# A change to a kernel

A Trainium2 kernel in raw Bass. Each change is traced through the code before it is run; then its result is given, and at the end why.

## The inputs

From the reference program:

~~~python
D_MODEL = 1024
BATCH = 1
SEQ = 256
DEPTH = 1
HEAD_DIM = 64
N_HEADS = D_MODEL // HEAD_DIM
N_FOX_HEADS = N_HEADS // 2
N_SB_HEADS = N_HEADS - N_FOX_HEADS
FOX_WIDTH = N_FOX_HEADS * HEAD_DIM
SB_WIDTH = N_SB_HEADS * HEAD_DIM
MIX_WIDTH = FOX_WIDTH + SB_WIDTH
IN_COLS = 3 * FOX_WIDTH + N_FOX_HEADS + 3 * SB_WIDTH
D_FF = ((8 * D_MODEL // 3 + 127) // 128) * 128
CONV_WIDTH = 3
BLOCK_Q = 128
EPS = 1e-6
DEPTH_2 = 2
N_MIXERS = 2
N_HEADS_2 = 8
HEAD_DIM_2 = D_MODEL // N_HEADS_2
ATTN_WIDTH = N_HEADS_2 * HEAD_DIM_2
BLOCK = 256
TOPK_BLOCKS = 3
QUERY_CHUNK = 32
D_FF_2 = int(math.ceil((8 * D_MODEL / 3) / 256) * 256)
N_ATTN_LAYERS = (DEPTH_2 + 1) // 2
N_CONV_LAYERS = DEPTH_2 // 2
_drawn_inputs = setup_inputs
def setup_inputs(seed=0):
    out = dict(first_inputs(seed))
    for name, value in second_inputs(seed + 1).items():
        if name != "x":
            out[name + "_2"] = value
    return out
def setup_inputs(seed=0):
    import zlib
    import numpy as np
    out = dict(_drawn_inputs(seed))
    spreads = {}
    factors = {'conv_b': 4.444, 'norm_mix_2': 4.657, 'norm_ffn_2': 6.76, 'q_gain_2': 8.0, 'k_gain_2': 8.0}
    for name, (base, spread) in spreads.items():
        noise = np.random.default_rng([zlib.crc32(name.encode()), seed]).standard_normal(out[name].shape)
        drawn = base * np.exp(spread * noise) if base else spread * noise
        out[name] = __import__('jax').numpy.asarray(drawn.astype(out[name].dtype))
    for name, factor in factors.items():
        out[name] = (out[name] * factor).astype(out[name].dtype)
    return out
~~~

## The kernel

This version passes the check below. Parts that the changes do not touch are left out, as marked.

~~~python
from contextlib import ExitStack
import concourse.bass as bass
from concourse import mybir
F32 = mybir.dt.float32
F32R = mybir.dt.float32r
ACT = mybir.ActivationFunctionType
ALU = mybir.AluOpType
AX = mybir.AxisListType
P = 128
T = 256
D = 1024
KT = D // P
FF = 2816
FT = FF // P
CW = 256
UNIT = 4 * CW
# ... lines 17 to 19 left out
IN1, OUT1, UP1, DOWN1 = 0, 12, 16, 38
QKV, OUT2, UP2, DOWN2 = 49, 61, 65, 87
IN3, OUT3, UP3, DOWN3, CHUNKS = 98, 110, 114, 136, 147
RAW = 4
SPLIT = 4
PAIRS = FF // CW
ADA = 24
ADA_W = 2048
V_ATTN, V_FOX, V_SB, V_FFN, V_FINAL, V_MIX2, V_FFN2 = 0, 8, 12, 16, 24, 32, 48
# ... lines 29 to 39 left out
VALUES1 = [(3, 1), (4, 0), (4, 1), (5, 0), (6, 1), (7, 0), (7, 1), (8, 0),
           (9, 0), (9, 1), (10, 0), (10, 1), (12, 0), (12, 1), (13, 0), (13, 0)]
SCORES2 = [(3, 0), (4, 0), (5, 0), (6, 0), (8, 0), (9, 0), (11, 0), (11, 1)]
PROBS2 = [(4, 0), (5, 0), (6, 0), (7, 0), (9, 0), (10, 0), (11, 1), (12, 1)]
VALUES2 = [(5, 0), (6, 0), (8, 0), (8, 1), (11, 0), (11, 1), (12, 1), (13, 1)]
# ... lines 45 to 50 stand in the diff
def at(const, step, i):
    return const if i is None else i * step + const
def heads_at(plan, c, h):
    return [head for head, slot in enumerate(plan) if slot == (c, h)]
def cols(const, step, i, size):
    return slice(const, const + size) if i is None else bass.ds(i * step + const, size)
def model_kernel(nc, x, attn_norm_g, w_in, forget_bias, fox_out_g, sb_out_g, w_out, ffn_norm_g, w_up,
# ... lines 58 to 60 left out
    with ctx:
        def sb(name, shape, dt=F32, stack=ctx):
            return stack.enter_context(nc.sbuf_tensor(name, shape, dt))
        def sem(name):
            return ctx.enter_context(nc.semaphore(name))
        w_raw = sb("w_raw", [P, RAW, 2 * UNIT])
        w_hi = sb("w_hi", [P, SPLIT, UNIT], F32R)
        w_lo = sb("w_lo", [P, SPLIT, UNIT], F32R)
        res = sb("res", [P, KT, T])
        act_hi = sb("act_hi", [P, KT, T], F32R)
        act_lo = sb("act_lo", [P, KT, T], F32R)
# ... lines 72 to 74 left out
        mod = sb("mod", [P, 2, 6 * KT])
        gain2 = sb("gain2", [P, 4, KT])
        silu_c = sb("silu_c", [P, KT])
        silu_e = sb("silu_e", [P, KT])
# ... lines 79 to 87 left out
        before = sb("before", [P, 2, P])
# ... lines 89 to 92 left out
        wf_raw = sb("wf_raw", [P, KT, 8])
        wf_hi = sb("wf_hi", [P, KT, 8], F32R)
        wf_lo = sb("wf_lo", [P, KT, 8], F32R)
# ... lines 96 to 101 left out
        phase = ExitStack()
        scr = sb("scr", [P, KT, T], stack=phase)
# ... lines 104 to 111 left out
        phase = ExitStack()
# ... lines 113 to 129 left out
        phase = ExitStack()
        hid_hi = sb("hid_hi", [P, FT, T], F32R, stack=phase)
        hid_lo = sb("hid_lo", [P, FT, T], F32R, stack=phase)
        conv = sb("conv", [P, 4, T], stack=phase)
        gated = sb("gated", [P, 2, T], stack=phase)
# ... lines 135 to 144 stand in the diff
        prob2_t = sb("prob2_t", [P, 2, 3 * P], stack=phase)
        h_sq = sb("h_sq", [P, 2 * T], stack=phase)
        h_a = sb("h_a", [P, 2 * T], stack=phase)
        h_y = sb("h_y", [P, 2 * T], stack=phase)
        h_t = sb("h_t", [P, 2 * T], stack=phase)
        phase.close()
        cgate, short, bprod = q2[:, 0:2, :], q2[:, 2:4, :], q2[:, 4:6, :]
        cu = q2[:, 6:8, :]
        bank = [ctx.enter_context(nc.psum_tensor(f"bank{n}", [P, 512], F32)) for n in range(8)]
        w_landed = [sem(f"w_landed{n}") for n in range(RAW)]
# ... lines 155 to 160 stand in the diff
        ada_zero = sem("ada_zero")
        ada_red = sem("ada_red")
        mod_done = sem("mod_done")
        x_landed = sem("x_landed")
        g_landed = sem("g_landed")
# ... lines 166 to 174 left out
        res_ready = sem("res_ready")
        sq_ready = sem("sq_ready")
# ... lines 177 to 222 left out
        hid_lo_r = sem("hid_lo_r")
# ... lines 224 to 249 left out
        def unit(buf, u):
            return buf[:, u % SPLIT, :]
        def raw_half(c, h):
            return w_raw[:, c % RAW, h * UNIT:(h + 1) * UNIT]
        def vcol(tile, n, step=0, i=None):
            return vec[:, tile, cols(n, step, i, 1)]
        order1 = [(kind, base + CW * g) for q, k, v in ((("fq", 0), ("fk", 512), ("fv", 1024)),
# ... lines 257 to 259 left out
        for n, c in enumerate(QK_AT):
            order2[c] = (("k", D), ("q", 0))[n % 2][0], (D, 0)[n % 2] + CW * (n // 2)
        for n, c in enumerate(V_AT):
            order2[c] = "v", 2 * D + CW * n
        order3 = [(kind, base + CW * g) for g in range(4) for kind, base in (("c", D), ("u", 2 * D), ("b", 0))]
        def rows(a, k=None):
            a = a if k is None else a[:, k, :]
            return a.rearrange("a (k p) -> (a k) p", p=P)
        vectors = [(0, V_FOX, rows(fox_out_g)), (0, V_SB, rows(sb_out_g)),
                   (0, V_FFN, rows(ffn_norm_g)), (0, V_FINAL, final_norm_g.rearrange("(k p) -> k p", p=P)),
                   (0, V_MIX2, rows(norm_mix_2)), (0, V_FFN2, rows(norm_ffn_2)), (0, V_QG, q_gain_2),
                   (0, V_KG, k_gain_2), (0, V_C, rows(c_2)), (3, 0, rows(b_ada_2)),
                   (V_CONVB[0], V_CONVB[1], rows(conv_b))]
        vectors += [(0, V_CONV2 + KT * k, rows(conv_w_2, k)) for k in range(3)]
        vectors += [(*V_TAP[k], rows(conv_w, k)) for k in range(3)]
        block = ctx.enter_context(nc.Block())
        @block.sync
        def _(sp):
            def wide(w):
                return w.rearrange("(k p) n -> p k n", p=P)
            def load(c, src, i=None):
                if c >= RAW:
                    sp.wait_ge(lo_ready, at(2 * (c - RAW) + 2, 8, i))
                dst = w_raw[:, c % RAW, :].rearrange("p (k n) -> p k n", n=src.shape[2])
                sp.dma_start(dst, src).then_inc(w_landed[c % RAW], 16)
            def load_gated(c0, w, straight):
                def pair(c, p, i):
                    for n in range(2):
                        load(c + n, w[:, :, cols(n * FF + CW * p, 2 * CW, i, CW)], i)
                for p in range(straight):
                    pair(c0 + 2 * p, p, None)
                with sp.Fori(0, (PAIRS - straight) // 2) as i:
                    for j in range(2):
                        pair(c0 + 2 * (straight + j), straight + j, i)
            def load_out(c0, w):
# ... lines 295 to 305 stand in the diff
            w = wide(w_in[0])
            for n, (_, col) in enumerate(order1):
                load(IN1 + n, w[:, :, col:col + CW])
                if n == 1:
                    for tile, row, src in vectors:
                        sp.dma_start(v_in[row:row + src.shape[0], tile, :], src).then_inc(v_landed, 16)
            load_out(OUT1, wide(w_out[0]))
            load_gated(UP1, wide(w_up[0]), 1)
            load_down(DOWN1, wide(w_down[0]))
            w = wide(w_qkv_2[0])
            for n, (_, col) in enumerate(order2):
                load(QKV + n, w[:, :, col:col + CW])
            load_out(OUT2, wide(w_o_2[0]))
            load_gated(UP2, wide(w_gate_up_2[0]), 3)
            load_down(DOWN2, wide(w_down_2[0]))
            w = wide(w_in_2[0])
            for n, (_, col) in enumerate(order3):
                load(IN3 + n, w[:, :, col:col + CW])
            load_out(OUT3, wide(w_out_2[0]))
            load_gated(UP3, wide(w_gate_up_2[1]), 1)
            load_down(DOWN3, wide(w_down_2[1]))
# ... lines 327 to 331 left out
        def _(pool):
# ... lines 333 to 351 left out
            for l in range(2):
                for s in range(3):
                    def fetch(j, i=None):
                        pool.dma_start(ada_raw[:, j, :], w_ada_2[l][cols(j * P, 2 * P, i, P), s * ADA_W:(s + 1) * ADA_W]
# ... lines 356 to 378 left out
        def _(act):
            def split(c, i=None):
                act.wait_ge(w_landed[c % RAW], at(16 * (c // RAW + 1), 16, i))
                for h in range(2):
                    split_unit(c, h, i)
            def split_unit(c, h, i=None):
                u = 2 * c + h
                if h == 0:
                    act.wait_ge(w_landed[c % RAW], at(16 * (c // RAW + 1), 16, i))
                if u >= SPLIT:
                    act.wait_ge(unit_done, at(u - SPLIT + 1, 8, i))
                act.activation(unit(w_hi, u), raw_half(c, h), ACT.Copy).then_inc(hi_ready, 1)
            def squares(n, version):
                for j in range(4):
                    act.wait_ge(res_ready, 4 * version + j + 1)
                    act.activation(scr[:, 2 * j:2 * j + 2, :], res[:, 2 * j:2 * j + 2, :],
                                   ACT.Square).then_inc(sq_ready, 1)
            def norm(n, m=None, shift=None, late=None):
                if late is not None:
                    split_unit(*late)
                act.wait_ge(na_ready, n + 1)
                act.activation(n_y[:], n_a[:], ACT.Ln, scale=-2.0).then_inc(ln_ready, 1)
                act.wait_ge(ln_ready, n + 1)
                act.activation(n_y[:], n_y[:], ACT.Exp, scale=-0.5).then_inc(y_ready, 1)
                if n in (1, 4, 6):
                    act.preload_act_table_set(SILU_SET)
                if m is None:
                    return
                for j in range(4):
                    act.wait_ge(hx_ready, 8 * m + 2 * j + 2)
                    if shift is None:
                        act.activation(act_hi[:, 2 * j:2 * j + 2, :], scr[:, 2 * j:2 * j + 2, :],
                                       ACT.Copy).then_inc(h_hi, 2)
                    else:
                        for k in (2 * j, 2 * j + 1):
                            act.activation(act_hi[:, k, :], scr[:, k, :], ACT.Identity,
                                           bias=shift(k)).then_inc(h_hi, 1)
            def gated_pair(c, pair, p, i, convolve):
                gate, val = bank[2 * (p % 2)], bank[2 * (p % 2) + 1]
                act.wait_ge(unit_done, at(2 * c + 4, 8, i))
                if convolve:
                    for q in range(4):
                        src = (gate, val)[q // 2][:, (q % 2) * T:(q % 2 + 1) * T]
                        f = (q // 2) * FT + 2 * p + q % 2
                        act.activation(conv[:, q, :], src, ACT.Identity, bias=vcol(2, 44 + f, 4, i),
                                       scale=vcol(2, f, 4, i)).then_inc(cv_lin, 1)
# ... lines 425 to 430 left out
                act.activation(hid_hi[:, cols(2 * p, 4, i, 2), :], hidden[:], ACT.Copy).then_inc(hid_hi_r, 1)
            def gated_layer(c0, pair0, straight, convolve):
                def step(c, pair, p, i):
                    split(c + 2, i)
                    split(c + 3, i)
                    gated_pair(c, pair, p, i, convolve)
                for p in range(straight):
                    step(c0 + 2 * p, pair0 + p, p, None)
                with act.Fori(0, (PAIRS - straight) // 2) as i:
                    for j in range(2):
                        p = straight + j
                        step(c0 + 2 * p, pair0 + p, p, i)
            def down_layer(c0):
                act.preload_act_table_set(LOG_EXP_SET)
                def rows(d, i=None):
# ... lines 446 to 461 stand in the diff
            squares(0, 0)
            act.wait_ge(f_landed, 32)
            act.activation(wf_hi[:], wf_raw[:], ACT.Copy).then_inc(wf_ready, 1)
            split_unit(0, 0)
            norm(0, 0, late=(0, 1))
            split(1)
            act.wait_ge(vec_ready, 4)
            act.activation(silu_e[:], vec[:, 0, V_C:V_C + KT], ACT.Exp, scale=-1.0).then_inc(silu_r, 1)
# ... lines 470 to 515 left out
            def forget_move(group):
                for n in range(4 * group, 4 * group + 4):
                    row, src = 64 * (1 - n % 2), slice(n % 2 * T, (n % 2 + 1) * T)
# ... lines 519 to 534 left out
            def output_hi(g):
                for j in (2 * g, 2 * g + 1):
                    act.wait_ge(ot_turned, j + 1)
                    for k in (2 * j, 2 * j + 1):
                        dst = fox_hi[:, k, :] if g == 0 else act_hi[:, k, :]
                        ins = act.activation(dst, bank[2 + j][:, (k % 2) * T:(k % 2 + 1) * T], ACT.Copy,
                                             scale=vcol(0, V_FOX + k))
                    ins.then_inc(ot1_hi, 1)
            for c in range(14):
                for h in range(2):
# ... lines 545 to 550 left out
                    split_unit(c + 2, h)
# ... lines 552 to 557 left out
                        output_rms(0)
                    if (c, h) == (10, 1):
                        output_hi(0)
            output_squares(1)
            output_rms(1)
# ... lines 563 to 577 stand in the diff
                if n:
                    act.wait_ge(qk_ss, n)
                act.activation(h_sq[:], src, ACT.Square)
                dst = (k2, q2)[n % 2][:, 2 * (n // 2):2 * (n // 2) + 2, :]
                act.activation(dst, src.rearrange("p (t n) -> p t n", n=T), ACT.Copy).then_inc(qk_sq, 1)
# ... lines 583 to 603 left out
            for c in range(15):
                for h in range(2):
                    split_unit(QKV + c + 2, h)
                    if h == 0 and c - 1 in QK_AT:
                        head_rms(QK_AT.index(c - 1))
# ... lines 609 to 621 stand in the diff
                if c % 3 == 1:
                    act.wait_ge(cu_ready, g + 1)
                    for t in range(2):
                        act.activation(short[:, t, :], cu[:, t, :], ACT.Identity, bias=0.0,
                                       scale=vcol(0, V_CONV2 + 2 * KT + 2 * g + t)).then_inc(sc_lin, 1)
                if c % 3 == 2:
                    act.wait_ge(sc_out, g + 1)
# ... lines 629 to 637 stand in the diff
                act.wait_ge(out_turned, 2 * t + 1)
                act.activation(o_sb[:, t, 0:512], bank[2 * t][:, :], ACT.Copy).then_inc(out_ready[t], 1)
        @block.vector
        def _(dve):
            seq = [0]
# ... lines 643 to 646 left out
            def split_unit(c, h, i=None):
                u = 2 * c + h
                dve.wait_ge(hi_ready, at(u + 1, 8, i))
                dve.tensor_tensor(unit(w_lo, u), raw_half(c, h), unit(w_hi, u).bitcast(F32),
                                  ALU.subtract).then_inc(lo_ready, 1)
            def split(c, i=None):
                for h in range(2):
                    split_unit(c, h, i)
            def ada(n, i=None):
                s, k = n % ADA // 8, n % 8
                if n % 8 == 0 or i is not None:
# ... lines 658 to 661 left out
                dve.scalar_tensor_tensor(ada_acc[:, s, :], ada_raw[:, n % 2, :], silu_c[:, cols(k, ada_step[0], i, 1)],
                                         ada_acc[:, s, :], ALU.mult, ALU.add).then_inc(ada_used, 1)
            ada_step = [4]
            def norm(n, gain, shift=None, version=None, late=None):
                dve.wait_ge(ss_ready, n + 1)
                dve.tensor_scalar(n_a[:], bank[SUM_BANK[n]][:, 0:T], -0.5 / D, -0.5 * EPS, ALU.mult,
                                  ALU.add).then_inc(na_ready, 1)
                if late is not None:
                    split_unit(*late)
                dve.wait_ge(y_ready, n + 1)
                link(dve.tensor_tensor(n_t[:], n_y[:], n_y[:], ALU.mult))
                link(dve.tensor_tensor(n_t[:], n_t[:], n_a[:], ALU.mult))
                link(dve.scalar_tensor_tensor(rstd[:], n_t[:], 1.5, n_y[:], ALU.add, ALU.mult))
                def part(k):
                    dst = scr if version is None else res
                    ins = dve.scalar_tensor_tensor(dst[:, k, :], res[:, k, :], gain(k), rstd[:], ALU.mult, ALU.mult)
                    if version is None:
                        ins.then_inc(hx_ready, 1)
                    elif k % 2:
                        ins.then_inc(res_ready, 1)
                def rest(j):
                    dve.wait_ge(h_hi, 8 * hn[0] + 2 * j + 2)
                    pair = slice(2 * j, 2 * j + 2)
                    if shift is None:
                        dve.tensor_tensor(act_lo[:, pair, :], scr[:, pair, :], act_hi[:, pair, :].bitcast(F32),
                                          ALU.subtract).then_inc(h_lo, 1)
                    else:
                        for k in (2 * j, 2 * j + 1):
                            ins = dve.scalar_tensor_tensor(act_lo[:, k, :], scr[:, k, :], shift(k),
                                                           act_hi[:, k, :].bitcast(F32), ALU.add, ALU.subtract)
                        ins.then_inc(h_lo, 1)
                for j in range(4):
                    part(2 * j)
                    part(2 * j + 1)
                    if version is None and j:
                        rest(j - 1)
                if version is None:
                    rest(3)
                    hn[0] += 1
# ... lines 701 to 711 stand in the diff
                if gate is None:
                    link(dve.tensor_tensor(res[:, pair, :], src[:].rearrange("p (t n) -> p t n", n=T), res[:, pair, :],
                                           ALU.add))
                else:
                    for t in range(2):
# ... lines 717 to 721 left out
            def gated_pair(c, pair, p, i, convolve):
                gate, val = bank[2 * (p % 2)], bank[2 * (p % 2) + 1]
                if convolve:
                    for half, (src, done) in enumerate(((gate, gate_conv), (val, val_conv))):
                        dve.wait_ge(cv_lin, at(4 * pair + 2 * half + 2, 8, i))
                        for tap in (1, 0):
                            lag = 2 - tap
                            for q in (2 * half, 2 * half + 1):
# ... lines 730 to 733 left out
                                ins = dve.scalar_tensor_tensor(conv[:, q, lag:T], src[:, (q % 2) * T:(q % 2 + 1) * T - lag],
                                                               vcol(tile, base + f, 4, i), conv[:, q, lag:T],
# ... lines 736 to 744 left out
                if pair or i is not None:
                    dve.wait_ge(hid_lo_r, at(pair, 2, i))
                dve.tensor_tensor(hidden[:], value, gated[:], ALU.mult).then_inc(prod_ready, 1)
                dve.wait_ge(hid_hi_r, at(pair + 1, 2, i))
                kt = cols(2 * p, 4, i, 2)
                dve.tensor_tensor(hid_lo[:, kt, :], hidden[:], hid_hi[:, kt, :].bitcast(F32),
                                  ALU.subtract).then_inc(hid_lo_r, 1)
            def gated_layer(c0, pair0, straight, convolve, ada0=None):
                def step(c, pair, p, i, j=None):
                    split(c + 2, i)
                    split(c + 3, i)
                    if ada0 is not None and i is not None:
                        ada(ada0 + j, i)
                    gated_pair(c, pair, p, i, convolve)
                for p in range(straight):
                    step(c0 + 2 * p, pair0 + p, p, None)
                ada_step[0] = 2
                with dve.Fori(0, (PAIRS - straight) // 2) as i:
                    for j in range(2):
                        p = straight + j
                        step(c0 + 2 * p, pair0 + p, p, i, j)
                ada_step[0] = 4
            def down_layer(c0, ada0, gate):
                def rows(d, i=None):
# ... lines 769 to 787 stand in the diff
                dve.wait_ge(ada_red, piece + 1)
                link(dve.tensor_tensor(mod[:, l, first:last + 1], bank[7][:, first:last + 1],
                                       vec[:, 3, 6 * KT * l + first:6 * KT * l + last + 1], ALU.add))
                dve.sem_inc(mod_done, 1)
                for n, (sc, g) in enumerate(((SC_M, V_MIX2), (SC_F, V_FFN2))):
                    if first <= sc <= last:
                        link(dve.scalar_tensor_tensor(gain2[:, 2 * l + n, :], mod[:, l, sc:sc + KT], 1.0,
                                                      vec[:, 0, g + KT * l:g + KT * (l + 1)], ALU.add, ALU.mult))
# ... lines 796 to 800 left out
            dve.tensor_copy(vec[:, 0, 0:KT], bank[4][:, 0:KT]).then_inc(g_ready, 1)
            dve.wait_ge(wf_ready, 1)
            dve.tensor_tensor(wf_lo[:], wf_raw[:], wf_hi[:].bitcast(F32), ALU.subtract).then_inc(wf_ready, 1)
            split_unit(0, 0)
            dve.wait_ge(res_ready, 4)
            dve.wait_ge(g_ready, 1)
            norm(0, lambda k: vcol(0, V_ATTN + k), late=(0, 1))
            split(1)
            for n in range(4):
                first = KT if n == 0 else 0
# ... lines 811 to 818 left out
            link(dve.tensor_tensor(silu_c[:], vec[:, 0, V_C:V_C + KT], silu_e[:], ALU.mult))
            def place(c):
# ... lines 821 to 823 left out
                dve.wait_ge(unit_done, 2 * c + 2)
                if kind[1] == "v":
                    base = CW * (c // 3)
                    dve.tensor_copy(v_tok[:, :, base:base + CW], src).then_inc(proj_free, 1)
                elif kind == "sq":
                    dve.tensor_scalar(q_sb[:, 2 * g:2 * g + 2, :], src, 0.125, None, ALU.mult).then_inc(proj_free, 1)
                else:
# ... lines 831 to 833 left out
                    for half in range(2):
                        rows = slice(64 * half, 64 * half + 64)
                        ins = dve.tensor_scalar(pad[rows, 4 * g + half:4 * g + 4:2, :], src[rows], scale, None, ALU.mult)
# ... lines 837 to 900 left out
            def output_lo(g):
                for j in (2 * g, 2 * g + 1):
                    dve.wait_ge(ot1_hi, j + 1)
                    for k in (2 * j, 2 * j + 1):
                        hi, lo = (fox_hi, fox_lo) if g == 0 else (act_hi, act_lo)
                        ins = dve.scalar_tensor_tensor(lo[:, k, :], bank[2 + j][:, (k % 2) * T:(k % 2 + 1) * T],
                                                       vcol(0, V_FOX + k), hi[:, k, :].bitcast(F32), ALU.mult, ALU.subtract)
                    ins.then_inc(ot1_lo, 1)
            EARLY = ((1, 1), (11, 1))
            for c in range(14):
                for h in range(2):
# ... lines 912 to 927 left out
                    split_unit(c + 2, h)
# ... lines 929 to 938 left out
                    if (c, h) in ADA_AT1:
                        ada(ADA_AT1.index((c, h)))
            output_mean(1)
            output_norm(1)
            output_lo(1)
# ... lines 944 to 956 stand in the diff
                a, src = (h_a[:], bank[7][:]) if n % 2 == 0 else (q_rms[:, 0, :], bank[7][:, 0:4])
                dve.tensor_scalar(a, src, -0.5 / P, -0.5 * EPS, ALU.mult, ALU.add).then_inc(qk_a, 1)
            def head_norm(n):
                dve.wait_ge(qk_y, n + 1)
                a, y, t = (h_a[:], h_y[:], h_t[:]) if n % 2 == 0 else (q_rms[:, 0, :], q_rms[:, 1, :], q_rms[:, 2, :])
# ... lines 962 to 966 left out
                else:
                    link(dve.scalar_tensor_tensor(t, t, 1.5, y, ALU.add, ALU.mult))
                    dst = k2[:, 2 * (n // 2):2 * (n // 2) + 2, :]
                    dve.scalar_tensor_tensor(dst, dst, qk_gain[:], t.rearrange("p (t n) -> p t n", n=T),
# ... lines 971 to 993 left out
            for c in range(14):
                for h in range(2):
                    split_unit(QKV + c + 2, h)
                    if h == 0 and c - 1 in QK_AT:
                        head_mean(QK_AT.index(c - 1))
                    if h == 1 and c in V_AT:
                        n = V_AT.index(c)
                        dve.wait_ge(unit_done, 2 * (QKV + c) + 2)
                        dve.tensor_copy(v2[:, :, CW * n:CW * (n + 1)], bank[c % 2][:].rearrange("p (t n) -> p t n", n=T)
                                        ).then_inc(v2_ready, 1)
                    attend2(c, h)
                    if h == 1 and c - 1 in QK_AT:
                        head_norm(QK_AT.index(c - 1))
                    if (c, h) in ADA_AT2:
                        ada(ADA + ADA_AT2.index((c, h)))
# ... lines 1009 to 1019 stand in the diff
                g = c // 3
                src = bank[c % 2][:].rearrange("p (t n) -> p t n", n=T)
                dve.wait_ge(unit_done, 2 * (IN3 + c) + 2)
                if c % 3 == 0:
                    link(dve.tensor_copy(cgate, src))
                    dve.sem_inc(proj_free, 1)
                elif c % 3 == 1:
# ... lines 1027 to 1029 left out
                    for tap in (1, 0):
                        lag = 2 - tap
                        for t in range(2):
# ... lines 1033 to 1036 left out
                            dve.scalar_tensor_tensor(short[:, t, lag:T], cu[:, t, 0:T - lag],
                                                     vcol(0, V_CONV2 + KT * tap + 2 * g + t), short[:, t, lag:T],
                                                     ALU.mult, ALU.add).then_inc(sc_tap, 1)
                else:
# ... lines 1041 to 1044 left out
                    dve.wait_ge(sc_hi, g + 1)
                    pair = slice(2 * g, 2 * g + 2)
                    dve.tensor_tensor(ot_lo[:, pair, :], bprod, ot_hi[:, pair, :].bitcast(F32),
                                      ALU.subtract).then_inc(sc_lo, 1)
            split(OUT3 + 2)
# ... lines 1050 to 1056 stand in the diff
            for t in range(2):
                dve.wait_ge(out_turned, 2 * t + 2)
                dve.tensor_copy(o_sb[:, t, 512:D], bank[2 * t + 1][:, :]).then_inc(out_ready[t], 1)
        @block.tensor
        def _(pe):
            def products(dst, a_hi, a_lo, b_hi, b_lo, start, stop):
                pe.matmul(dst, a_hi, b_hi, start=start, stop=False, skip_group_check=True)
                pe.matmul(dst, a_hi, b_lo, start=False, stop=False, skip_group_check=True)
                return pe.matmul(dst, a_lo, b_hi, start=False, stop=stop, skip_group_check=True)
            def half_chunk(c, h, dst, src_hi, src_lo, i=None, ready=None, moving=False):
                u = 2 * c + h
                pe.wait_ge(lo_ready, at(u + 1, 8, i))
                whi, wlo = unit(w_hi, u), unit(w_lo, u)
                for k in range(4 * h, 4 * h + 4):
                    if ready is not None:
                        ready(k)
                    for t in range(2):
                        o = dst[:, t * T:(t + 1) * T]
                        first, last = k == 0 and t == 0, k == KT - 1
                        if moving:
                            w = slice((k % 4) * CW, (k % 4 + 1) * CW)
                            tok = slice(t * P, (t + 1) * P)
                            ins = products(o, src_hi[:, k, tok], src_lo[:, k, tok], whi[:, w], wlo[:, w], first, last)
                        else:
                            w = slice((k % 4) * CW + t * P, (k % 4) * CW + (t + 1) * P)
                            ins = products(o, whi[:, w], wlo[:, w], src_hi[:, k, :], src_lo[:, k, :], first, last)
                ins.then_inc(unit_done, 1)
            def chunk(c, dst, src_hi, src_lo, i=None, ready=None):
                for h in range(2):
# ... lines 1086 to 1101 stand in the diff
            def square_sums(n):
                for j in range(4):
                    pe.wait_ge(sq_ready, 4 * n + j + 1)
                    for k in (2 * j, 2 * j + 1):
                        ins = pe.matmul(bank[SUM_BANK[n]][:, 0:T], ones[:], scr[:, k, :], start=k == 0, stop=k == KT - 1)
                ins.then_inc(ss_ready, 1)
            def gated_layer(c0, pair0, straight, norm_no):
                def step(c, pair, p, i, ready=None):
                    if pair > 1 or i is not None:
                        pe.wait_ge(prod_ready, at(pair - 1, 2, i))
                    chunk(c, bank[2 * (p % 2)], act_hi, act_lo, i, ready)
                    chunk(c + 1, bank[2 * (p % 2) + 1], act_hi, act_lo, i)
                for p in range(straight):
                    step(c0 + 2 * p, pair0 + p, p, None, operand(norm_no) if p == 0 else None)
                with pe.Fori(0, (PAIRS - straight) // 2) as i:
                    for j in range(2):
                        p = straight + j
                        step(c0 + 2 * p, pair0 + p, p, i)
            def down_layer(c0, pair0):
                def rows(d, i=None):
                    pe.wait_ge(hid_lo_r, at(pair0 + d + 1, 4, i))
                    for h in range(2):
                        u = 2 * (c0 + d) + h
                        pe.wait_ge(lo_ready, at(u + 1, 8, i))
                        kt = 2 * d + h
                        for o in range(KT):
                            w = slice(o * P, (o + 1) * P)
                            ins = products(bank[4 + o // 2][:, (o % 2) * T:(o % 2 + 1) * T], unit(w_hi, u)[:, w],
# ... lines 1130 to 1140 stand in the diff
                if piece:
                    pe.wait_ge(mod_done, piece)
                for m in range(first, last + 1):
                    ins = pe.matmul(bank[7][:, m:m + 1], ada_acc[:, m // 16, m % 16 * P:(m % 16 + 1) * P], ones[:, 0:1],
# ... lines 1145 to 1154 left out
            pe.transpose(bank[4][:, 0:KT], v_in[0:KT, 0, :], ident[0:KT, 0:KT]).then_inc(g_turned, 1)
# ... lines 1156 to 1161 left out
            def forget_rows():
                pe.wait_ge(wf_ready, 2)
                for k in range(KT):
                    pe.wait_ge(h_lo, k // 2 + 1)
                    ins = products(bank[2][0:8, 0:T], wf_hi[:, k, :], wf_lo[:, k, :], act_hi[:, k, :], act_lo[:, k, :],
                                   k == 0, k == KT - 1)
# ... lines 1168 to 1223 left out
            def weighted_values(h):
# ... lines 1225 to 1227 left out
                d = slice(64 * (h % 8), 64 * (h % 8) + 64)
# ... lines 1229 to 1262 left out
            def out1_chunk(n, h):
# ... lines 1264 to 1267 left out
                output_chunk(OUT1, n, h, lambda k: (fox_hi if k < 4 else act_hi)[:, k, :],
                             lambda k: (fox_lo if k < 4 else act_lo)[:, k, :],
                             lambda k: pe.wait_ge(ot1_lo, k // 2 + 1))
            for c in range(14):
                if 2 <= c < 12:
                    pe.wait_ge(proj_free, c - 1)
                for h in range(2):
                    if c < 12:
                        half_chunk(c, h, bank[c % 2], act_hi, act_lo, ready=operand(0) if c == 0 else None,
# ... lines 1277 to 1294 left out
            gated_layer(UP1, 0, 1, 1)
            down_layer(DOWN1, 0)
# ... lines 1297 to 1312 left out
            def attend2(c, half):
                for s in heads_at(SCORES2, c, half):
# ... lines 1315 to 1318 left out
                    pe.matmul(b[:, 0:P], q2[:, s, 0:P], k2[:, s, 0:P], start=True, stop=True)
                    pe.matmul(b[:, P:3 * P], q2[:, s, P:T], k2[:, s, :], start=True, stop=True).then_inc(s2_done, 1)
# ... lines 1321 to 1339 left out
            def out2_chunk(n, h):
# ... lines 1341 to 1344 left out
                output_chunk(OUT2, n, h, lambda k: ot_hi[:, k, :], lambda k: ot_lo[:, k, :],
                             lambda k: pe.wait_ge(o2_lo, k + 1))
            for c in range(16):
# ... lines 1348 to 1352 left out
                for h in range(2):
                    if c < 12:
                        half_chunk(QKV + c, h, bank[c % 2], act_hi, act_lo, ready=operand(2) if c == 0 else None,
# ... lines 1356 to 1363 left out
            gated_layer(UP2, PAIRS, 3, 3)
            down_layer(DOWN2, PAIRS)
            square_sums(5)
            mod_sums(4)
            for c in range(12):
                if c >= 2:
                    pe.wait_ge(proj_free, 12 + c - 1)
                chunk(IN3 + c, bank[c % 2], act_hi, act_lo, ready=operand(4) if c == 0 else None)
            pe.wait_ge(proj_free, 24)
            for n in range(4):
                for h in range(2):
                    output_chunk(OUT3, n, h, lambda k: ot_hi[:, k, :], lambda k: ot_lo[:, k, :],
# ... lines 1376 to 1379 left out
            gated_layer(UP3, 2 * PAIRS, 1, 5)
            down_layer(DOWN3, 2 * PAIRS)
# ... lines 1382 to 1405 left out
~~~

## The check

Each version is built for the chip and then run in the instruction-level simulator with its race detector on. The run must end, and the outputs must be finite and agree with the reference within bounds. A version can fail by a data race, a semaphore race, a deadlock, NaN or inf, wrong values, a read of memory that it has not written, or a refusal by the build. The simulator fills memory that was never written with NaN and refuses most reads of bytes that still belong to an earlier tile.

## Change 1, to the kernel above

~~~diff
--- before.py
+++ after.py
@@ -45,6 +45,7 @@
 ADA_AT1 = [(1, 0), (1, 1), (2, 1), (3, 1), (4, 0), (4, 1), (5, 1), (6, 1), (7, 0), (7, 1), (10, 0), (10, 1),
            (11, 1), (12, 0), (12, 1)]
 ADA_AT2 = [(0, 0), (2, 0), (5, 0), (7, 0), (8, 0), (10, 0), (12, 0), (13, 0)]
+BANKS_DONE = {OUT1: 0, DOWN1: 1, OUT2: 4, DOWN2: 5, OUT3: 8, DOWN3: 9}
 QK_AT, V_AT = (0, 1, 2, 3, 5, 6, 8, 9), (4, 7, 10, 11)
 SH_M, SC_M, G_M, SH_F, SC_F, G_F = (KT * n for n in range(6))
 PIECES = ((0, 0, 15), (0, 16, 31), (0, 32, 47), (1, 0, 15), (1, 16, 31), (1, 32, 39), (1, 40, 47))
@@ -135,10 +136,10 @@
         hidden = sb("hidden", [P, 2, T], stack=phase)
         phase.close()
         phase = ExitStack()
+        q2 = sb("q2", [P, KT, T], stack=phase)
+        k2 = sb("k2", [P, KT, T], stack=phase)
         ot_hi = sb("ot_hi", [P, KT, T], F32R, stack=phase)
         ot_lo = sb("ot_lo", [P, KT, T], F32R, stack=phase)
-        q2 = sb("q2", [P, KT, T], stack=phase)
-        k2 = sb("k2", [P, KT, T], stack=phase)
         v2 = sb("v2", [P, 2, D], stack=phase)
         logit2 = sb("logit2", [P, 2, 3 * P], stack=phase)
         prob2 = sb("prob2", [P, 2, 3 * P], stack=phase)
@@ -155,6 +156,7 @@
         hi_ready = sem("hi_ready")
         lo_ready = sem("lo_ready")
         unit_done = sem("unit_done")
+        bank_done = sem("bank_done")
         proj_free = sem("proj_free")
         ada_landed = [sem(f"ada_landed{n}") for n in range(2)]
         ada_used = sem("ada_used")
@@ -295,11 +297,12 @@
                 for n in range(4):
                     load(c0 + n, w[:, 4 * (n // 2):4 * (n // 2) + 4, n % 2 * 2 * CW:(n % 2 + 1) * 2 * CW])
             def load_down(c0, w):
-                for d in range(3):
+                for d in range(2):
                     load(c0 + d, w[:, 2 * d:2 * d + 2, :])
                 with sp.Fori(0, 2) as i:
                     for j in range(4):
-                        load(c0 + 3 + j, w[:, cols(6 + 2 * j, 8, i, 2), :], i)
+                        load(c0 + 2 + j, w[:, cols(4 + 2 * j, 8, i, 2), :], i)
+                load(c0 + 10, w[:, 20:22, :])
             for t in range(2):
                 sp.dma_start(x_in[:, t, :], x[0, t * P:(t + 1) * P, :]).then_inc(x_landed, 16)
             sp.dma_start(v_in[0:KT, 0, :], rows(attn_norm_g)).then_inc(g_landed, 16)
@@ -446,16 +449,17 @@
                     if d:
                         split_unit(c0 + d + 1, 1, i)
                     split_unit(c0 + d + 2, 0, i)
-                for d in range(3):
-                    rows(d)
+                rows(0)
+                rows(1)
                 if c0 == DOWN3:
-                    for d in range(3, 9):
+                    for d in range(2, 9):
                         rows(d)
                     split_unit(c0 + 10, 1)
                     return
                 with act.Fori(0, 2) as i:
                     for j in range(4):
-                        rows(3 + j, i)
+                        rows(2 + j, i)
+                split_unit(c0 + 11, 1)
             act.preload_act_table_set(LOG_EXP_SET)
             act.dma_start(wf_raw[:], w_in[0].rearrange("(k p) n -> p k n", p=P)[:, :, 1536:1544]).then_inc(f_landed, 16)
             act.dma_start(fbias[:], forget_bias.rearrange("a n -> n a")).then_inc(f_landed, 16)
@@ -563,15 +567,16 @@
             act.wait_ge(unit_done, 2 * OUT1)
             output_hi(1)
             split(OUT1 + 4)
-            split_unit(OUT1 + 5, 0)
             squares(1, 1)
-            norm(1, 1, late=(UP1 + 1, 1))
+            norm(1, 1, late=(UP1 + 1, 0))
+            split_unit(UP1 + 1, 1)
             gated_layer(UP1, 0, 1, True)
             down_layer(DOWN1)
             squares(2, 2)
-            norm(2, late=(QKV + 1, 1))
+            norm(2, late=(QKV + 1, 0))
             squares(3, 3)
             norm(3, 2, shift=lambda k: mod[:, 0, SH_M + k:SH_M + k + 1])
+            split_unit(QKV + 1, 1)
             def head_squares(n):
                 act.wait_ge(unit_done, 2 * (QKV + QK_AT[n]) + 2)
                 src = bank[QK_AT[n] % 2][:, :]
@@ -609,13 +614,14 @@
                     if h == 1 and c in QK_AT:
                         head_squares(QK_AT.index(c))
                     attend2(c, h)
-            split_unit(UP2 + 1, 0)
             squares(4, 4)
-            norm(4, 3, shift=lambda k: mod[:, 0, SH_F + k:SH_F + k + 1], late=(UP2 + 1, 1))
+            norm(4, 3, shift=lambda k: mod[:, 0, SH_F + k:SH_F + k + 1], late=(UP2 + 1, 0))
+            split_unit(UP2 + 1, 1)
             gated_layer(UP2, PAIRS, 3, False)
             down_layer(DOWN2)
             squares(5, 5)
-            norm(5, 4, shift=lambda k: mod[:, 1, SH_M + k:SH_M + k + 1], late=(IN3 + 1, 1))
+            norm(5, 4, shift=lambda k: mod[:, 1, SH_M + k:SH_M + k + 1], late=(IN3 + 1, 0))
+            split_unit(IN3 + 1, 1)
             for c in range(12):
                 split(IN3 + c + 2)
                 g = c // 3
@@ -629,9 +635,9 @@
                     act.activation(ot_hi[:, 2 * g:2 * g + 2, :], bprod, ACT.Copy).then_inc(sc_hi, 1)
             for n in range(3):
                 split(OUT3 + n + 2)
-            split_unit(OUT3 + 5, 0)
             squares(6, 6)
-            norm(6, 5, shift=lambda k: mod[:, 1, SH_F + k:SH_F + k + 1], late=(UP3 + 1, 1))
+            norm(6, 5, shift=lambda k: mod[:, 1, SH_F + k:SH_F + k + 1], late=(UP3 + 1, 0))
+            split_unit(UP3 + 1, 1)
             gated_layer(UP3, 2 * PAIRS, 1, False)
             down_layer(DOWN3)
             for t in range(2):
@@ -701,11 +707,13 @@
             hn = [0]
             def add_up(c0, gate=None):
                 for n in (2, 3):
-                    split_unit(c0 + n + 2, 0)
                     if n == 2:
-                        split_unit(c0 + n + 2, 1)
-                    dve.wait_ge(unit_done, 2 * (c0 + n) + 2)
+                        split(c0 + 4)
                     for j in (2 * n - 4, 2 * n - 3):
+                        if j == 2:
+                            dve.wait_ge(bank_done, BANKS_DONE[c0] + 1)
+                        else:
+                            dve.wait_ge(unit_done, 2 * (c0 + n) + 2)
                         update(bank[j], j, gate)
             def update(src, j, gate):
                 pair = slice(2 * j, 2 * j + 2)
@@ -769,19 +777,23 @@
                     if d:
                         split_unit(c0 + d + 1, 1, i)
                     split_unit(c0 + d + 2, 0, i)
-                for d in range(3):
-                    rows(d)
+                rows(0)
+                rows(1)
                 if c0 == DOWN3:
-                    for d in range(3, 9):
+                    for d in range(2, 9):
                         rows(d)
                     split_unit(c0 + 10, 1)
                 else:
                     with dve.Fori(0, 2) as i:
                         for j in range(4):
                             ada(ada0 + j, i)
-                            rows(3 + j, i)
-                dve.wait_ge(unit_done, 2 * (c0 + 11))
+                            rows(2 + j, i)
+                    split_unit(c0 + 11, 1)
                 for j in range(4):
+                    if j < 3:
+                        dve.wait_ge(bank_done, BANKS_DONE[c0] + j + 1)
+                    else:
+                        dve.wait_ge(unit_done, 2 * (c0 + 11))
                     update(bank[4 + j], j, gate)
             def modulation(piece):
                 l, first, last = PIECES[piece]
@@ -944,13 +956,15 @@
             for n in range(len(ADA_AT1), 16):
                 ada(n)
             add_up(OUT1)
-            norm(1, lambda k: vcol(0, V_FFN + k), late=(UP1 + 1, 1))
+            norm(1, lambda k: vcol(0, V_FFN + k), late=(UP1 + 1, 0))
+            split_unit(UP1 + 1, 1)
             modulation(0)
             gated_layer(UP1, 0, 1, True)
             down_layer(DOWN1, 16, None)
-            norm(2, lambda k: vcol(0, V_FINAL + k), version=3, late=(QKV + 1, 1))
+            norm(2, lambda k: vcol(0, V_FINAL + k), version=3, late=(QKV + 1, 0))
             modulation(1)
             norm(3, lambda k: gain2[:, 0, k:k + 1], shift=lambda k: mod[:, 0, SH_M + k:SH_M + k + 1])
+            split_unit(QKV + 1, 1)
             modulation(2)
             def head_mean(n):
                 dve.wait_ge(qk_ss, n + 1)
@@ -1009,11 +1023,13 @@
                     for s in heads_at(SCORES2, c, h):
                         weights2(s)
             add_up(OUT2, lambda k: mod[:, 0, G_M + k:G_M + k + 1])
-            norm(4, lambda k: gain2[:, 1, k:k + 1], shift=lambda k: mod[:, 0, SH_F + k:SH_F + k + 1], late=(UP2 + 1, 1))
+            norm(4, lambda k: gain2[:, 1, k:k + 1], shift=lambda k: mod[:, 0, SH_F + k:SH_F + k + 1], late=(UP2 + 1, 0))
+            split_unit(UP2 + 1, 1)
             modulation(3)
             gated_layer(UP2, PAIRS, 3, False, ADA + 8)
             down_layer(DOWN2, ADA + 16, lambda k: mod[:, 0, G_F + k:G_F + k + 1])
-            norm(5, lambda k: gain2[:, 2, k:k + 1], shift=lambda k: mod[:, 1, SH_M + k:SH_M + k + 1], late=(IN3 + 1, 1))
+            norm(5, lambda k: gain2[:, 2, k:k + 1], shift=lambda k: mod[:, 1, SH_M + k:SH_M + k + 1], late=(IN3 + 1, 0))
+            split_unit(IN3 + 1, 1)
             modulation(4)
             for c in range(12):
                 split(IN3 + c + 2)
@@ -1050,7 +1066,8 @@
             split(OUT3 + 3)
             add_up(OUT3, lambda k: mod[:, 1, G_M + k:G_M + k + 1])
             modulation(5)
-            norm(6, lambda k: gain2[:, 3, k:k + 1], shift=lambda k: mod[:, 1, SH_F + k:SH_F + k + 1], late=(UP3 + 1, 1))
+            norm(6, lambda k: gain2[:, 3, k:k + 1], shift=lambda k: mod[:, 1, SH_F + k:SH_F + k + 1], late=(UP3 + 1, 0))
+            split_unit(UP3 + 1, 1)
             modulation(6)
             gated_layer(UP3, 2 * PAIRS, 1, False)
             down_layer(DOWN3, None, lambda k: mod[:, 1, G_F + k:G_F + k + 1])
@@ -1086,16 +1103,25 @@
                     half_chunk(c, h, dst, src_hi, src_lo, i, ready)
             def output_chunk(c0, n, h, k_hi, k_lo, ready=None):
                 u = 2 * (c0 + n) + h
+                if n == 3 and h == 0:
+                    return
                 pe.wait_ge(lo_ready, u + 1)
-                for r in range(2):
-                    k = 4 * (n // 2) + 2 * h + r
-                    if ready is not None:
-                        ready(k)
-                    for o in range(4):
-                        w = slice(r * 2 * CW + o * P, r * 2 * CW + (o + 1) * P)
-                        dst = bank[2 * (n % 2) + o // 2][:, (o % 2) * T:(o % 2 + 1) * T]
-                        ins = products(dst, unit(w_hi, u)[:, w], unit(w_lo, u)[:, w], k_hi(k), k_lo(k),
-                                       k == 0 and o % 2 == 0, k == KT - 1)
+                tiles = range(2) if n < 3 else range(-2, 2)
+                for outputs in (range(4),) if n < 3 else (range(2), range(2, 4)):
+                    for r in tiles:
+                        k = 4 * (n // 2) + 2 * h + r
+                        if ready is not None and outputs[0] == 0:
+                            ready(k)
+                        w_unit = u if r >= 0 else u - 1
+                        for o in outputs:
+                            w = slice(r % 2 * 2 * CW + o * P, r % 2 * 2 * CW + (o + 1) * P)
+                            dst = bank[2 * (n % 2) + o // 2][:, (o % 2) * T:(o % 2 + 1) * T]
+                            ins = products(dst, unit(w_hi, w_unit)[:, w], unit(w_lo, w_unit)[:, w], k_hi(k), k_lo(k),
+                                           k == 0 and o % 2 == 0, k == KT - 1)
+                        if n == 3 and outputs[0] == 2 and r == -1:
+                            ins.then_inc(unit_done, 1)
+                    if n == 3 and outputs[0] == 0:
+                        ins.then_inc(bank_done, 1)
                 ins.then_inc(unit_done, 1)
             def operand(n):
                 return lambda k: pe.wait_ge(h_lo, 4 * n + k // 2 + 1) if k % 2 == 0 else None
@@ -1130,11 +1156,24 @@
                                            unit(w_lo, u)[:, w], hid_hi[:, cols(kt, 8, i, 1), :], hid_lo[:, cols(kt, 8, i, 1), :],
                                            kt == 0 and o % 2 == 0, False)
                         ins.then_inc(unit_done, 1)
-                for d in range(3):
-                    rows(d)
+                rows(0)
+                rows(1)
                 with pe.Fori(0, 2) as i:
                     for j in range(4):
-                        rows(3 + j, i)
+                        rows(2 + j, i)
+                pe.wait_ge(hid_lo_r, pair0 + 11)
+                pe.wait_ge(lo_ready, 2 * (c0 + 11))
+                for j in range(4):
+                    for h in range(2):
+                        u, kt = 2 * (c0 + 10) + h, 20 + h
+                        for o in (2 * j, 2 * j + 1):
+                            w = slice(o * P, (o + 1) * P)
+                            ins = products(bank[4 + j][:, (o % 2) * T:(o % 2 + 1) * T], unit(w_hi, u)[:, w],
+                                           unit(w_lo, u)[:, w], hid_hi[:, kt, :], hid_lo[:, kt, :], False, h == 1)
+                        if j == 3:
+                            ins.then_inc(unit_done, 1)
+                    if j < 3:
+                        ins.then_inc(bank_done, 1)
             def mod_sums(piece):
                 l, first, last = PIECES[piece]
                 pe.wait_ge(ada_used, ADA * l + 8 * (last // 16 + 1))
~~~

### Trace

1. The hunks in order.
- `BANKS_DONE`: a table of base counts for the new semaphore.
- Allocation: `q2`, `k2` now precede `ot_hi`, `ot_lo`, 8192 B each.
- New semaphore `bank_done`.
- Sync `load_down`: 2 straight chunks, 8 looped, 1 straight.
- ACT `down_layer`: two straight rows, the loop from 2, then `split_unit(c0 + 11, 1)`.
- ACT norms: half 0 of the late chunk goes into `norm`, half 1 after it.
- DVE `add_up`: a bank wait for j=2. DVE `down_layer`: bank waits for j<3. DVE norms mirror ACT.
- PE `output_chunk`: n=3 is fused over both units and goes bank by bank. PE `down_layer`: chunk 10 goes bank by bank.

2. Can `bank_done` counts disagree? An output layer gives one increment (n=3, `outputs[0] == 0`); a down layer gives three (j=0,1,2). Running totals before each layer: OUT1 0, DOWN1 1, OUT2 4, DOWN2 5, OUT3 8, DOWN3 9. These are the table's six entries. DVE waits base+1, base+2, base+3. Only PE increments, and its matmuls complete in program order.

3. Does fused n=3 compute the same sums? `range(-2, 2)` with h=1 gives k = 6+r = 4,5,6,7. For r=-2,-1, `w_unit` is u-1 and `r % 2` gives 0,1; for r=0,1 it is u and 0,1. Outputs 0,1 write bank 2, outputs 2,3 write bank 3. `start` needs k==0, so nothing is cleared; bits from n=1 remain and the matmuls accumulate. Stop falls at k=7. `ready(k)` is called for all four k in the first pass and covers the second.

4. Does h=0 returning early lose a count? The second pass increments `unit_done` after r=-1, output 3. Unit u-1 has then been read for outputs 0 to 3. The final increment follows for u. Two units, two increments, in order.

5. Can the fused wait deadlock? For c0=12, PE waits `lo_ready` 32, needing unit 31 split. ACT splits it after `unit_done` 28, which n=1 (units 26,27) supplies. Unit 33 (chunk 16, h=1) needs 30, supplied by n=2. Unit 34 now sits in `norm`, after `squares`; it needs 31, the new mid increment. PE reaches it without unit 34. Unit 35 needs 32. Closed.

6. Do ACT and DVE split in the same order? OUT1: ACT 32,33, squares, 34 in norm, 35 afterwards. DVE: 32,33 in `add_up` at n=2, then 34 between `na_ready` and `y_ready`, then 35. For OUT2, ACT's c=14 trip splits QKV+16 = UP2, and DVE does so in `add_up`. For OUT3, ACT's n=2 splits OUT3+4 and DVE's `add_up` does. PE's first gated chunk needs only 32,33 plus `h_lo`, and ACT/DVE norm loops wait on no later `unit_done`. The QKV case, with half 1 after norm 3, leaves `square_sums` free of weights; chunk QKV itself was split in the down layer.

7. Down splits. Gated layers finish with chunks c0 and c0+1. `rows(0)`: (c0+2,0). `rows(1)`: (c0+2,1),(c0+3,0). Loop middle, i=0 j=3, d=5: (c0+6,1),(c0+7,0). Last, d=9: (c0+10,1),(c0+11,0); then (c0+11,1), and late gives (c0+12,0). No unit is missed. For DOWN3, d runs to 8, ending (c0+9,1),(c0+10,0), and (c0+10,1) closes. Unit 2c0+22 waits 2c0+19; 2c0+23 waits 2c0+20; both come from d≤9, before the final block. Unit 2c0+24 waits 2c0+21, the j=3 h=0 increment, when unit 2c0+20 has been read for all banks.

8. Loads. Looped d=2+j+4i reads rows 4+2j+8i, equal to 2d; d=9 reads 18,19, and the last load 20:22. The `lo_ready` step 8 and landed step 16 fit four chunks a trip.

9. PE final block. d=10: kt=20,21, `hid_lo_r` ≥ pair0+11 and `lo_ready` ≥ 2(c0+11). Bank 4+j takes o=2j,2j+1 as in the loop. No start. `unit_done` rises by two at j=3, so 22 for the layer. DVE's bank 7 wait of 2(c0+11) is met only by the last. The removed common wait leaves banks 4,5,6 covered by increments 1,2,3. PE then writes only later banks, so no bank conflict arises. The PSUM page of the Trainium skill says different banks may be accessed together.

10. Early updates start `squares` early, and `scr` may share bytes with phase tiles (the closing of its phase is among omitted lines; assume it shares offset 0, bytes 0 to 8191). In the down layer `hid_hi` starts at 0 with 1024 B per kt. The final block reads kt 20,21: bytes 20480 to 22527; `hid_lo` starts at 22528. `squares` writes at most below 8192, kt 0 to 7, whose reads ended before `bank_done`. No overlap.

11. In OUT2 and OUT3, bank 2's update allows `squares` j=2 to write bytes 4096 to 6143 while PE reads `ot_hi[:, 4..7]` for bank 3. With `ot_hi` at 0 those would collide. The new order puts `ot_hi` at 16384 and `ot_lo` at 24576. The swap removes the collision. OUT1 n=3 reads `act_hi`/`act_lo`, permanent tiles, rewritten only after the square sums.

12. Does `q2` at offset 0 bring a new clash with `scr`? After norm 3, the first `q2` write waits `unit_done` of QKV chunk 1, itself after every `h_lo`, so after both readers of `scr`. `squares(4)` follows `res_ready`, after PE's output chunks, after the scores that read `q2`. In layer three `cgate` is written after `unit_done` of IN3; `bprod` and `cu` are finished before `proj_free`/`sc_lo`-gated output work and `squares(6)`. UP layers write `hid_hi` after their own units. `v2` and later offsets do not move, since the four swapped tiles are equal in size.

13. Does PE write a bank DVE still reads? `square_sums` follows all PE blocks and waits `sq_ready` of its j=0, as before. `SUM_BANK` is omitted; its relation to updates of later j is unaltered: one update finished, the others possibly running. `mod_sums` on bank 7 comes after all four `sq_ready`, hence after bank 7's update. Final transposes lie in omitted lines; the printed copies show banks 0 to 3, whereas the last updates read 4 to 7.

14. Forecast. Counts, slot reuse and order agree everywhere printed. The riskiest new access is ACT's `squares` j=2 writing `scr` while PE still accumulates bank 3; `ot_hi` at byte 16384 closes it, and for the down layers reads limited to kt 20,21 do. The remaining doubt rests on omitted phase allocations. A pass is expected.

Verdict before the run: it passes the check (chance of passing: 86 in 100).

### Result

The version passed the check.

## Why change 1 passed

A near version failed with a data race:

~~~text
RaceCondition: Single-core race (core 0)
WRITE(scr) without proper synchronization with prior op READ(ot_hi) which is PE instruction #3456, but this WRITE is only synchronized with PE instructions through #3450.
Prior Instruction I-6985 :  PE Matmult out=[dt.float32@bank3_set+256:[[512, 128], [1, 256]]] in=[dt.float32r@ot_hi_set+1024:[[2048, 128], [1, 256]], dt.float32r@w_lo_set+384:[[4096, 128], [1, 128]]] start_tensor_calc=False stop_tensor_calc=False tile_size=(128, 128) tile_position=(0, 0) 
[cut]
~~~

From that version to this one:

~~~diff
--- before.py
+++ after.py
@@ -137,8 +137,8 @@
         phase.close()
         phase = ExitStack()
+        q2 = sb("q2", [P, KT, T], stack=phase)
+        k2 = sb("k2", [P, KT, T], stack=phase)
         ot_hi = sb("ot_hi", [P, KT, T], F32R, stack=phase)
         ot_lo = sb("ot_lo", [P, KT, T], F32R, stack=phase)
-        q2 = sb("q2", [P, KT, T], stack=phase)
-        k2 = sb("k2", [P, KT, T], stack=phase)
         v2 = sb("v2", [P, 2, D], stack=phase)
         logit2 = sb("logit2", [P, 2, 3 * P], stack=phase)
~~~

The riskiest place is the fused last output chunk. PE signals `bank_done` after outputs 0 and 1, then makes a second pass over k 4 to 7 for bank 3. Meanwhile `add_up` updates from bank 2 on that signal, `res_ready` rises, and `squares` j=2 writes `scr[:, 4:6]`, bytes 4096 to 6143 of each partition.

In the near version `ot_hi` came first in its phase. The message shows that `scr` overlapped it: the PE read at `ot_hi_set+1024` is fp32 element 1024, k=4, byte 4096. Its output `bank3_set+256` is output 3, and `w_lo_set+384` is r=-2, o=3. Slot 0 fits unit 128, so this is OUT2. PE #3456 is the sixth matmul after #3450, matching outputs 2 and 3 at three products each. So #3450 is very likely the one that carries `bank_done`.

This version allocates `q2` and `k2` first, which moves `ot_hi` to byte 16384 and `ot_lo` to 24576 of the phase, beyond the 8192 B of `scr`. `q2` now shares those bytes, but in OUT2 its readers on PE, the scores, precede the last output chunk in PE order. The deciding rule, that a write needs an ordering with every earlier read of the same bytes, is the message's.

On a chip. No chip run of this version is shown, and a pass in the simulator leaves that open.

The trace in hindsight. The forecast was right, and step 11 decided it: it named `squares` j=2, bytes 4096 to 6143, the bank 3 reads and the move of `ot_hi`, which is the pair in the near version's message.

Step 12 is false in "`squares(4)` follows `res_ready`, after PE's output chunks". Its j=2 part needs only `bank_done`, given before the bank 3 pass, and j=0 and 1 need only chunk n=2. The scores are still earlier, so the conclusion holds.

Step 10 assumed the start of `scr` from left-out lines; the message confirms its overlap with `ot_hi`. Step 13 left `SUM_BANK` and the final transposes open; the pass settles both for the simulator only.

To carry over. When one wait for a whole output layer is split into a signal per bank, list what the released engines then write, and compare its bytes with every operand that the matmuls of the remaining banks still read, including tiles of another allocation phase.
